# More seven-product row pairs in both feed-forward blocks, with the weight, hidden-state and staging tiles moved into separate pools

A Trainium2 kernel in Tile, reviewed for correctness before it was run.

## The reference

~~~python
import math
import jax, jax.numpy as jnp
from jax import lax
import numpy as np
D_MODEL = 2048
BATCH = 1
SEQ = 256
DEPTH = 1
N_MEM = 256
D_FF = 5632
MIX_WIDTH = D_MODEL
DIFF_WIDTH = MIX_WIDTH // 2
CONV_WIDTH = MIX_WIDTH - DIFF_WIDTH
DIFF_HEADS = 8
DIFF_VDIM = DIFF_WIDTH // DIFF_HEADS
DIFF_QKDIM = DIFF_VDIM // 2
CONV_GROUPS = 8
CONV_K = 31
ROT_DIM = DIFF_QKDIM // 4
ROPE_THETA = 500000.0
XATTN_HEADS = 4
XATTN_HDIM = 128
XATTN_WIDTH = XATTN_HEADS * XATTN_HDIM
Q_BLOCK = 128
EPS = 1e-6
IN_COLS = 3 * DIFF_WIDTH + 2 * CONV_WIDTH
kernel_name = "hybrid_diffattn_conformer_conv_macaron"
def rms_norm(x, g):
    xf = x.astype(jnp.float32)
    y = xf * lax.rsqrt(jnp.mean(xf * xf, axis=-1, keepdims=True) + EPS)
    return (y * g.astype(jnp.float32)).astype(x.dtype)
def layer_norm(x, g, b):
    xf = x.astype(jnp.float32)
    mu = jnp.mean(xf, axis=-1, keepdims=True)
    var = jnp.mean(jnp.square(xf - mu), axis=-1, keepdims=True)
    y = (xf - mu) * lax.rsqrt(var + EPS)
    return (y * g.astype(jnp.float32) + b.astype(jnp.float32)).astype(x.dtype)
def swiglu(h, w_gate, w_up, w_down):
    return (jax.nn.silu(h @ w_gate) * (h @ w_up)) @ w_down
def rope_cos_sin(positions):
    inv_freq = ROPE_THETA ** (-jnp.arange(0, ROT_DIM, 2, dtype=jnp.float32) / ROT_DIM)
    ang = positions.astype(jnp.float32)[..., None] * inv_freq
    return jnp.cos(ang), jnp.sin(ang)
def apply_partial_rope(x, cos, sin):
    cos = cos[:, :, None, None, :]
    sin = sin[:, :, None, None, :]
    xr = x[..., :ROT_DIM].astype(jnp.float32)
    xp = x[..., ROT_DIM:]
    x1, x2 = xr[..., :ROT_DIM // 2], xr[..., ROT_DIM // 2:]
    rot = jnp.concatenate([x1 * cos - x2 * sin, x2 * cos + x1 * sin], axis=-1)
    return jnp.concatenate([rot.astype(x.dtype), xp], axis=-1)
def causal_diff_attention(q, k, v, lam):
    b, s, h, _, d = q.shape
    nblk = s // Q_BLOCK
    scale = 1.0 / math.sqrt(d)
    qb = q.reshape(b, nblk, Q_BLOCK, h, 2, d).transpose(1, 0, 2, 3, 4, 5)
    kpos = jnp.arange(s)
    def one_block(args):
        qi, i = args
        sc = jnp.einsum('bqhcd,bkhcd->bhcqk', qi, k).astype(jnp.float32) * scale
        qpos = i * Q_BLOCK + jnp.arange(Q_BLOCK)
        mask = kpos[None, :] <= qpos[:, None]
        sc = jnp.where(mask, sc, -jnp.inf)
        p = jax.nn.softmax(sc, axis=-1)
        a = p[:, :, 0] - lam * p[:, :, 1]
        return jnp.einsum('bhqk,bkhe->bqhe', a.astype(v.dtype), v)
    out = lax.map(one_block, (qb, jnp.arange(nblk)))
    return out.transpose(1, 0, 2, 3, 4).reshape(b, s, h, v.shape[-1])
def conformer_conv_group(val, gate, conv_w, conv_b, ln_g, ln_b):
    u = val * jax.nn.sigmoid(gate)
    y = lax.conv_general_dilated(
        u, conv_w[:, None, :],
        window_strides=(1,), padding=[(CONV_K - 1, 0)],
        dimension_numbers=('NWC', 'WIO', 'NWC'),
        feature_group_count=CONV_WIDTH)
    y = y + conv_b
    return jax.nn.silu(layer_norm(y, ln_g, ln_b))
def memory_cross_attention(h, mem_h, w_q, w_kv, q_g, k_g, w_o):
    b, s, _ = h.shape
    q = rms_norm((h @ w_q).reshape(b, s, XATTN_HEADS, XATTN_HDIM), q_g)
    kv = mem_h @ w_kv
    k = rms_norm(kv[..., :XATTN_WIDTH].reshape(b, N_MEM, XATTN_HEADS, XATTN_HDIM), k_g)
    v = kv[..., XATTN_WIDTH:].reshape(b, N_MEM, XATTN_HEADS, XATTN_HDIM)
    sc = jnp.einsum('bqhd,bkhd->bhqk', q, k).astype(jnp.float32) * (1.0 / math.sqrt(XATTN_HDIM))
    p = jax.nn.softmax(sc, axis=-1)
    o = jnp.einsum('bhqk,bkhd->bqhd', p.astype(v.dtype), v).reshape(b, s, XATTN_WIDTH)
    return o @ w_o
def setup_inputs(seed: int = 0) -> dict:
    key = jax.random.key(seed)
    ks = iter(jax.random.split(key, 40))
    def nrm(shape, scale):
        return jax.random.normal(next(ks), shape, jnp.float32) * scale
    def gain(shape):
        return 1.0 + 0.02 * jax.random.normal(next(ks), shape, jnp.float32)
    L = DEPTH
    return {
        "x": nrm((BATCH, SEQ, D_MODEL), 1.0),
        "mem": nrm((BATCH, N_MEM, D_MODEL), 1.0),
        "positions": jnp.broadcast_to(jnp.arange(SEQ, dtype=jnp.int32), (BATCH, SEQ)),
        "ffn1_norm_g": gain((L, D_MODEL)),
        "ffn1_w_gate": nrm((L, D_MODEL, D_FF), D_MODEL ** -0.5),
        "ffn1_w_up": nrm((L, D_MODEL, D_FF), D_MODEL ** -0.5),
        "ffn1_w_down": nrm((L, D_FF, D_MODEL), D_FF ** -0.5),
        "mix_norm_g": gain((L, D_MODEL)),
        "w_in": nrm((L, D_MODEL, IN_COLS), D_MODEL ** -0.5),
        "q_norm_g": gain((L, DIFF_QKDIM)),
        "k_norm_g": gain((L, DIFF_QKDIM)),
        "lambda_q1": nrm((L, DIFF_QKDIM), 0.1),
        "lambda_k1": nrm((L, DIFF_QKDIM), 0.1),
        "lambda_q2": nrm((L, DIFF_QKDIM), 0.1),
        "lambda_k2": nrm((L, DIFF_QKDIM), 0.1),
        "diff_head_norm_g": gain((L, DIFF_VDIM)),
        "conv_w": nrm((L, CONV_K, CONV_WIDTH), CONV_K ** -0.5),
        "conv_b": nrm((L, CONV_WIDTH), 0.02),
        "conv_ln_g": gain((L, CONV_WIDTH)),
        "conv_ln_b": nrm((L, CONV_WIDTH), 0.02),
        "w_out": nrm((L, MIX_WIDTH, D_MODEL), MIX_WIDTH ** -0.5),
        "xattn_norm_g": gain((L, D_MODEL)),
        "mem_norm_g": gain((L, D_MODEL)),
        "xattn_w_q": nrm((L, D_MODEL, XATTN_WIDTH), D_MODEL ** -0.5),
        "xattn_w_kv": nrm((L, D_MODEL, 2 * XATTN_WIDTH), D_MODEL ** -0.5),
        "xattn_q_norm_g": gain((L, XATTN_HDIM)),
        "xattn_k_norm_g": gain((L, XATTN_HDIM)),
        "xattn_w_o": nrm((L, XATTN_WIDTH, D_MODEL), XATTN_WIDTH ** -0.5),
        "ffn2_norm_g": gain((L, D_MODEL)),
        "ffn2_w_gate": nrm((L, D_MODEL, D_FF), D_MODEL ** -0.5),
        "ffn2_w_up": nrm((L, D_MODEL, D_FF), D_MODEL ** -0.5),
        "ffn2_w_down": nrm((L, D_FF, D_MODEL), D_FF ** -0.5),
    }
def reference(x, mem, positions,
              ffn1_norm_g, ffn1_w_gate, ffn1_w_up, ffn1_w_down,
              mix_norm_g, w_in, q_norm_g, k_norm_g,
              lambda_q1, lambda_k1, lambda_q2, lambda_k2, diff_head_norm_g,
              conv_w, conv_b, conv_ln_g, conv_ln_b, w_out,
              xattn_norm_g, mem_norm_g, xattn_w_q, xattn_w_kv,
              xattn_q_norm_g, xattn_k_norm_g, xattn_w_o,
              ffn2_norm_g, ffn2_w_gate, ffn2_w_up, ffn2_w_down):
    b, s, _ = x.shape
    cos, sin = rope_cos_sin(positions)
    for l in range(DEPTH):
        x = x + 0.5 * swiglu(rms_norm(x, ffn1_norm_g[l]), ffn1_w_gate[l], ffn1_w_up[l], ffn1_w_down[l])
        h = rms_norm(x, mix_norm_g[l])
        p = h @ w_in[l]
        q = p[..., :DIFF_WIDTH].reshape(b, s, DIFF_HEADS, 2, DIFF_QKDIM)
        k = p[..., DIFF_WIDTH:2 * DIFF_WIDTH].reshape(b, s, DIFF_HEADS, 2, DIFF_QKDIM)
        v = p[..., 2 * DIFF_WIDTH:3 * DIFF_WIDTH].reshape(b, s, DIFF_HEADS, DIFF_VDIM)
        c_val = p[..., 3 * DIFF_WIDTH:3 * DIFF_WIDTH + CONV_WIDTH]
        c_gate = p[..., 3 * DIFF_WIDTH + CONV_WIDTH:]
        q = apply_partial_rope(rms_norm(q, q_norm_g[l]), cos, sin)
        k = apply_partial_rope(rms_norm(k, k_norm_g[l]), cos, sin)
        lambda_init = 0.8 - 0.6 * math.exp(-0.3 * l)
        lam = (jnp.exp(jnp.sum(lambda_q1[l].astype(jnp.float32) * lambda_k1[l].astype(jnp.float32)))
               - jnp.exp(jnp.sum(lambda_q2[l].astype(jnp.float32) * lambda_k2[l].astype(jnp.float32)))
               + lambda_init)
        o_diff = causal_diff_attention(q, k, v, lam)
        o_diff = rms_norm(o_diff, diff_head_norm_g[l]) * (1.0 - lambda_init)
        o_diff = o_diff.reshape(b, s, DIFF_WIDTH)
        o_conv = conformer_conv_group(c_val, c_gate, conv_w[l], conv_b[l], conv_ln_g[l], conv_ln_b[l])
        x = x + jnp.concatenate([o_diff, o_conv], axis=-1) @ w_out[l]
        x = x + memory_cross_attention(rms_norm(x, xattn_norm_g[l]), rms_norm(mem, mem_norm_g[l]),
                                       xattn_w_q[l], xattn_w_kv[l],
                                       xattn_q_norm_g[l], xattn_k_norm_g[l], xattn_w_o[l])
        x = x + 0.5 * swiglu(rms_norm(x, ffn2_norm_g[l]), ffn2_w_gate[l], ffn2_w_up[l], ffn2_w_down[l])
    return x
_drawn_inputs = setup_inputs
def setup_inputs(seed=0):
    import zlib
    import numpy as np
    out = dict(_drawn_inputs(seed))
    spreads = {}
    factors = {'ffn1_norm_g': 5.31,
     'mix_norm_g': 2.916,
     'q_norm_g': 5.829,
     'k_norm_g': 5.052,
     'lambda_q1': 8.0,
     'diff_head_norm_g': 6.2,
     'conv_b': 3.85,
     'conv_ln_g': 6.941,
     'conv_ln_b': 8.0,
     'xattn_norm_g': 8.0,
     'mem_norm_g': 8.0,
     'xattn_q_norm_g': 8.0,
     'xattn_k_norm_g': 8.0,
     'ffn2_norm_g': 8.0}
    for name, (base, spread) in spreads.items():
        noise = np.random.default_rng([zlib.crc32(name.encode()), seed]).standard_normal(out[name].shape)
        drawn = base * np.exp(spread * noise) if base else spread * noise
        out[name] = __import__('jax').numpy.asarray(drawn.astype(out[name].dtype))
    for name, factor in factors.items():
        out[name] = (out[name] * factor).astype(out[name].dtype)
    return out
~~~

## The kernel before

This version passed the check below.

Parts that the change does not touch are left out, as marked.

~~~python
from contextlib import ExitStack
import concourse.bass as bass
import concourse.tile as tile
from concourse import mybir
from concourse.masks import make_identity
F32 = mybir.dt.float32
F32R = mybir.dt.float32r
BF16 = mybir.dt.bfloat16
I32 = mybir.dt.int32
AF = mybir.ActivationFunctionType
ALU = mybir.AluOpType
AX = mybir.AxisListType
PSUM = bass.MemoryType.PSUM
P = 128
D = 2048
DFF = 5632
KD = D // P
EPS = 1e-6
NEG = -1e30
TAPS = 31
START_X = 4
START_S = 7
WARM = 8
AHEAD = 0
RAWS, SPLITS = 3, 7
S_IN = (1, 3)
ORDER_0 = tuple(range(8))
ORDER_IN = (0, 1, 2, 3, 4, 5, 6, 7)
S_DOWN = {4: 2, 3: 1}
ORDER_DOWN = {4: (1, 3, 4, 0, 5, 2, 6, 7), 3: (1, 3, 2, 0, 4, 5)}
QK_PREP, QK_SCALE, HEADS = (1, 1), (2, 1), (4, 2)
G_FFN1, G_MIX, G_XATT, G_MEM, G_FFN2 = 0, 16, 32, 48, 64
C_CONVB, C_LNG, C_LNB, C_DG, C_XQ, C_XK, C_QG, C_KG = 80, 88, 96, 104, 105, 106, 107, 108
NCOL = 109
INV_FREQ = [1.0, 0.1939227432012558, 0.03760603070259094, 0.007292664609849453,
            0.0014142135623842478, 0.00027424818836152554,
            5.3182957344688475e-05, 1.0313385246263351e-05]
MAGIC = 12582912.0
INV_2PI = 0.15915494309189535
TP1 = 6.28125
TP2 = 0.001934051513671875
TP3 = 1.255422830581665e-06
TP4 = 2.430840251310684e-10
PI_LO = 3.1415925
def hybrid_layer(ctx, tc, x, head, xT, mem, memT, pos, convw, bvec, w):
    nc = tc.nc
    V, S, T, G = nc.vector, nc.scalar, nc.tensor, nc.gpsimd
    ctx.enter_context(nc.allow_non_contiguous_dma(reason="positions, one int per partition"))
    const = ctx.enter_context(tc.tile_pool(name="const", bufs=1))
    stat = ctx.enter_context(tc.tile_pool(name="stat", bufs=2))
    xtp = ctx.enter_context(tc.tile_pool(name="xtp", bufs=4))
    xsp = ctx.enter_context(tc.tile_pool(name="xsp", bufs=len(S_IN)))
    accp = ctx.enter_context(tc.tile_pool(name="accp", bufs=1, space=PSUM))
    tpp = ctx.enter_context(tc.tile_pool(name="tpp", bufs=2, space=PSUM))
    ph = {}
    waiting = []
    def later(steps, fn):
# ... lines 58 to 71 left out
    X = [[const.tile([P, 512], F32, name=f"x{tb}{n}") for n in range(4)] for tb in range(2)]
# ... lines 73 to 76 left out
    gT = const.tile([P, NCOL], F32, name="gT")
    V.tensor_copy(out=gT, in_=headsb[:, :NCOL])
    warm = stat.tile([P, 512], BF16, tag="junk", name="warm", bufs=1)
    V.memset(warm, 0.0)
    wps = tpp.tile([P, 512], F32, tag="tp", name="warm_ps")
    for i in range(WARM):
        T.matmul(wps, warm[:, :P], warm, start=True, stop=True)
    ident = const.tile([P, P], F32, name="ident")
    make_identity(nc, ident)
    half = const.tile([P, 16], F32, name="half")
    V.memset(half, -0.5)
    def preload(func):
        t = stat.tile([P, 1], F32, tag="pre", name="pre", bufs=1)
        S.activation(out=t, in_=half[:, 0:1], func=func)
    preload(AF.Silu)
    def col(i):
        return gT[:, i:i + 1]
    def rpow(out, in_, n):
        G.tensor_tensor(out=out, in0=in_, in1=half[:, :n], op=ALU.pow)
    last, first_x = [], []
    def behind(ins):
        order = ExitStack()
        for i in ins:
            order.enter_context(tc.issue_after(i.ins))
        return order
    def behind_last(fn):
        with behind(list(last)):
            fn()
    def weight_tiles():
        wp = ph["w"]
        return (wp.tile([P, 2, 512], F32, tag="raw", name="raw", bufs=4),
                wp.tile([P, 2, 512], F32R, tag="wh", name="wh"),
                wp.tile([P, 2, 512], F32R, tag="wl", name="wl"))
    def split_tiles():
        return (ph["w"].tile([P, 2, 512], F32R, tag="wh", name="wh"),
                ph["w"].tile([P, 2, 512], F32R, tag="wl", name="wl"))
    def split(raw, wh, wl):
        last[:] = [S.copy(out=wh, in_=raw),
                   V.tensor_tensor(out=wl, in0=raw, in1=wh.bitcast(F32), op=ALU.subtract)]
    def proj(stats, srcs, evac, acc=None):
        nj = len(srcs)
        per = 2 if nj == 2 else 4
        nk = len(stats)
        fresh = acc is None
        acc = acc or [[accp.tile([P, 512], F32, tag=f"acc{tb}{j}", name=f"acc{tb}{j}") for j in range(nj)]
               for tb in range(2)]
        for k0 in range(0, nk, per):
            ks = list(range(k0, min(k0 + per, nk)))
            wt = {}
            for j in range(nj):
                for a in range(0, len(ks), 2):
                    rows = stats[ks[a]][3]
                    raw, wh, wl = weight_tiles()
                    nc.sync.dma_start(
                        out=raw, in_=srcs[j][rows * P:(rows + 2) * P, :].rearrange("(c p) n -> p c n", p=P))
                    split(raw, wh, wl)
                    for b in range(2):
                        wt[ks[a] + b, j] = (wh[:, b, :], wl[:, b, :])
            ending = evac is not None and k0 + per >= nk
            for tb in range(2):
                for js in ([[j] for j in range(nj)] if ending else [list(range(nj))]):
                    for k in ks:
                        h, l, i, _ = stats[k]
                        hs = h[:, i, tb * P:(tb + 1) * P]
                        ls = l[:, i, tb * P:(tb + 1) * P]
                        for j in js:
                            T.matmul(acc[tb][j], hs, wt[k, j][0], start=(fresh and k == 0), stop=False)
                            T.matmul(acc[tb][j], hs, wt[k, j][1], start=False, stop=False)
                        for j in js:
                            T.matmul(acc[tb][j], ls, wt[k, j][0], start=False, stop=(ending and k == nk - 1))
                if ending:
                    evac(tb, acc[tb])
            step()
        return acc
    def rows_pair(wsrc, row):
        return wsrc[row * P:(row + 2) * P, :].rearrange("(c p) n -> p c n", p=P)
    def passes(acc, hs, ls, w, start, stop):
        T.matmul(acc, hs, w[0], start=start, stop=False)
        T.matmul(acc, hs, w[1], start=False, stop=False)
        T.matmul(acc, ls, w[0], start=False, stop=stop)
    def quad(parts, srcs, middle, evac, first=False):
        acc = [[accp.tile([P, 512], F32, tag=f"acc{tb}{j}", name=f"acc{tb}{j}") for j in range(2)]
               for tb in range(2)]
        begun = set()
        seven = [i for i, p in enumerate(parts) if p()[4]]
        q = None
        for n, part in enumerate(parts):
            h, l, i0, row, sums = part()
            raw = ph["w"].tile([P, 4, 512], F32, tag="raw", name="raw", bufs=RAWS)
            wa, wb = split_tiles(), split_tiles()
            if first and n == 0:
                for b in range(2):
                    for j in range(2):
                        pos = (0, 1, 3, 2)[2 * b + j]
                        nc.sync.dma_start(out=raw[:, pos, :], in_=srcs[j][(row + b) * P:(row + b + 1) * P, :])
                        t = wa if pos < 2 else wb
                        with behind(first_x):
                            split(raw[:, pos, :], t[0][:, pos % 2, :], t[1][:, pos % 2, :])
                    first_hooks[b]()
            else:
                nc.sync.dma_start(out=raw[:, 0:4:3, :], in_=rows_pair(srcs[0], row))
                nc.sync.dma_start(out=raw[:, 1:3, :], in_=rows_pair(srcs[1], row))
                split(raw[:, 0:2, :], *wa)
                if sums:
                    split(raw[:, 3, :], wb[0][:, 1, :], wb[1][:, 1, :])
                else:
                    split(raw[:, 2:4, :], *wb)
            ev0, ev1, od1, od0 = [tuple(t[:, c, :] for t in w) for w in (wa, wb) for c in range(2)]
            def at(b, tb):
                return [t[:, i0 + b, tb * P:(tb + 1) * P] for t in (h, l)]
            if sums:
                V.tensor_tensor(out=raw[:, 1:3, :], in0=raw[:, 1:3, :], in1=raw[:, 2:4, :], op=ALU.add)
                V.tensor_tensor(out=raw[:, 3, :], in0=raw[:, 3, :], in1=raw[:, 1, :], op=ALU.add)
                V.tensor_tensor(out=raw[:, 0, :], in0=raw[:, 0, :], in1=raw[:, 3, :], op=ALU.add)
                wc, wd = split_tiles(), split_tiles()
                split(raw[:, 1:3, :], *wc)
                split(raw[:, 0:4:3, :], *wd)
                t3, t1, t4, t2 = [tuple(t[:, c, :] for t in w) for w in (wc, wd) for c in range(2)]
                sh, sl = sums
                def s(c):
                    return [t[:, c, :] for t in (sh, sl)]
                if q is None:
                    q = {"p1": tpp.tile([P, 512], F32, tag="tp", name="p1"),
                         "q6": tpp.tile([P, 512], F32, tag="tp", name="q6"),
                         "q57": ph["q"].tile([P, 2, 512], F32, tag="q57", name="q57")}
# ... lines 202 to 228 left out
    def combine(q, pool):
        p1 = pool.tile([P, 512], F32, tag="p1", name="p1s", bufs=1)
        S.copy(out=p1, in_=q["p1"])
        u = pool.tile([P, 512], F32, tag="u", name="us", bufs=1)
        V.tensor_tensor(out=u, in0=q["q6"], in1=p1, op=ALU.subtract)
        vw = pool.tile([P, 2, 512], F32, tag="vw", name="vw", bufs=1)
        V.tensor_tensor(out=vw, in0=q["q57"], in1=u.unsqueeze(1).broadcast_to([P, 2, 512]), op=ALU.add)
        return p1, vw
    def token_sums(pool, bufs, o0, e0, o1, e1):
        s = ph["f"].tile([P, 4, P], F32, tag="sraw", name="sraw", bufs=1)
# ... lines 239 to 242 left out
        sh = pool.tile([P, 4, P], F32R, tag="sh", name="sh", bufs=bufs)
        sl = pool.tile([P, 4, P], F32R, tag="sl", name="sl", bufs=bufs)
        S.copy(out=sh, in_=s)
        V.tensor_tensor(out=sl, in0=s, in1=sh.bitcast(F32), op=ALU.subtract)
        return sh, sl
    def row_sums(raws, g):
        f = ph["f"].tile([P, 2, 256], F32, tag="xsf", name="xsf", bufs=1)
        for c in range(2):
            S.activation(out=f[:, c, :], in_=raws[c], func=AF.Copy, scale=col(g + c))
        return token_sums(xsp, len(S_IN), f[:, 1, 0:P], f[:, 0, 0:P], f[:, 1, P:], f[:, 0, P:])
    def squares(src, ssq, tb, n, junk):
        S.activation(out=junk, in_=src, func=AF.Square, accum_out=ssq[:, tb, n:n + 1])
    def turned(pool, srcs, g0, tags, names, pair=None):
        h = pool.tile([P, 4, 256], F32R, tag=tags[0], name=names[0])
        l = pool.tile([P, 4, 256], F32R, tag=tags[1], name=names[1])
        for a in range(2):
            tp = tpp.tile([P, 2, 256], F32, tag="tp", name="tp")
# ... lines 260 to 268 left out
            if pair:
                pair(a, tp)
        return h, l
    def hi_lo(h, l, raw, g, c):
        return [S.activation(out=h[:, c, :], in_=raw, func=AF.Copy, scale=col(g)),
                V.scalar_tensor_tensor(out=l[:, c, :], in0=raw, scalar=col(g), in1=h[:, c, :].bitcast(F32),
                                       op0=ALU.mult, op1=ALU.subtract)]
    def rstd_of(ssq, name):
        ms = stat.tile([P, 2], F32, tag="ms", name="ms_" + name)
        V.tensor_reduce(out=ms, in_=ssq, axis=AX.X, op=ALU.add)
        V.tensor_scalar(out=ms, in0=ms, scalar1=1.0 / D, scalar2=EPS, op0=ALU.mult, op1=ALU.add)
        r = stat.tile([P, 2], F32, tag="rstd", name="rstd_" + name)
        rpow(r, ms, 2)
        return r
    class Norm:
        def __init__(self, g0, name, sums=()):
# ... lines 285 to 287 left out
            self.ssq = stat.tile([P, 2, 4], F32, tag="ssq", name="ssq_" + name)
        def sq(self, tb, n):
            junk = stat.tile([P, 512], BF16, tag="junk", name="junk", bufs=1)
# ... lines 291 to 298 left out
        def parts(self, order, seven):
            return [lambda i=i: (*(self.grp[i // 2] or (None, None)), 2 * (i % 2), 2 * i,
                                 i in seven and self.sums.get(i, True)) for i in order]
        def finish(self):
            self.r = rstd_of(self.ssq, self.name)
        def stats(self):
            return LazyStats(self)
        def rs(self, tb):
            return self.r[:, tb:tb + 1]
    class LazyStats:
        def __init__(self, norm):
            self.norm = norm
        def __len__(self):
            return KD
        def __getitem__(self, k):
            h, l = self.norm.grp[k // 4] if self.norm.grp[k // 4] else (None, None)
            return (h, l, k % 4, k)
    def after_x(norm, tb, n):
        norm.sq(tb, n)
        if tb == 1:
            later(1 if n % 2 == 0 else 2, lambda: norm.turn(n))
            if n == 3:
                later(2, norm.finish)
    def ffn(norm, wg, wu, wd, groups, done):
        with tc.tile_pool(name="wf", bufs=SPLITS, reuse_waits="tile") as wf, \
                tc.tile_pool(name="ffn", bufs=2, reuse_waits="tile") as fp, \
                tc.tile_pool(name="qp", bufs=1, space=PSUM) as qp:
            ph.update(w=wf, f=fp, q=qp)
            c0 = 0
            for gi, ng in enumerate(groups):
                hts, hsums, hold = {}, {}, {}
                s_down = S_DOWN[ng]
                for c in range(c0, c0 + ng):
                    hts[c] = (fp.tile([P, 4, 256], F32R, tag="hth", name="hth", bufs=max(groups)),
                              fp.tile([P, 4, 256], F32R, tag="htl", name="htl", bufs=max(groups)))
                    start = norm is n1 and c == 0
                    sevens = () if start else S_IN
                    rest = {}
                    def middle(q, rest=rest):
                        p1, vw = combine(q, fp)
                        y = fp.tile([P, 512], F32, tag="y", name="ys", bufs=1)
                        V.tensor_tensor(out=y, in0=vw[:, 0, :], in1=q["q57"][:, 1, :], op=ALU.add)
                        rest.update({(0, 0): (p1, ALU.add), (0, 1): (vw[:, 0, :], ALU.add),
                                     (1, 0): (vw[:, 1, :], ALU.subtract), (1, 1): (y, ALU.add)})
                    def evac(tb, acc, c=c, rest=rest, end=(c == c0 + ng - 1), pairs=(c - c0 < s_down)):
                        acc = list(acc)
                        for j in range(2):
                            if rest:
                                t = fp.tile([P, 512], F32, tag="full", name="full")
                                V.tensor_tensor(out=t, in0=acc[j], in1=rest[tb, j][0], op=rest[tb, j][1])
                                acc[j] = t
                        s = fp.tile([P, 512], F32, tag="s", name="s")
                        S.activation(out=s, in_=acc[0], func=AF.Silu, scale=norm.rs(tb))
                        h = fp.tile([P, 512], F32, tag="h", name="h", bufs=4)
                        V.scalar_tensor_tensor(out=h, in0=acc[1], scalar=norm.rs(tb), in1=s,
                                               op0=ALU.mult, op1=ALU.mult)
                        def turn():
                            tp = tpp.tile([P, 4, P], F32, tag="tp", name="tp")
                            for i in range(4):
                                T.transpose(tp[:, i, :], h[:, i * P:(i + 1) * P], ident)
                            hh = hts[c][0][:, :, tb * P:(tb + 1) * P]
                            S.copy(out=hh, in_=tp)
                            V.tensor_tensor(out=hts[c][1][:, :, tb * P:(tb + 1) * P], in0=tp,
                                            in1=hh.bitcast(F32), op=ALU.subtract)
                            if pairs:
                                if tb == 0:
                                    hold[c] = fp.tile([P, 2, 2, P], F32, tag="hold", name="hold", bufs=1)
                                f = hold[c]
                                S.copy(out=f[:, tb], in_=tp[:, 0:2, :])
                                if tb:
                                    hsums[c] = token_sums(fp, max(S_DOWN.values()), f[:, 0, 1, :], f[:, 0, 0, :],
                                                          f[:, 1, 1, :], f[:, 1, 0, :])
                        later(2 if end else 7, turn)
                    quad(norm.parts(ORDER_0 if start else ORDER_IN, sevens),
                         [wg[:, c * 512:(c + 1) * 512], wu[:, c * 512:(c + 1) * 512]], middle, evac, first=start)
                final = gi == len(groups) - 1
                for n0 in (0, 2):
                    def middle(q, n0=n0):
                        p1, vw = combine(q, fp)
                        for tb, j, t, f in ((0, 0, p1, 0.5), (0, 1, vw[:, 0, :], 0.5), (1, 0, vw[:, 1, :], -0.5),
                                            (1, 1, vw[:, 0, :], 0.5), (1, 1, q["q57"][:, 1, :], 0.5)):
                            xt = X[tb][n0 + j]
                            V.scalar_tensor_tensor(out=xt, in0=t, scalar=f, in1=xt, op0=ALU.mult, op1=ALU.add)
                    def evac(tb, acc, n0=n0):
                        for j in range(2):
                            xt = X[tb][n0 + j]
                            V.scalar_tensor_tensor(out=xt, in0=acc[j], scalar=0.5, in1=xt,
                                                   op0=ALU.mult, op1=ALU.add)
                            if final:
                                done(tb, n0 + j)
                    parts = [lambda c=c0 + i // 2, a=i % 2, i=i: (*hts[c], 2 * a, c * 4 + 2 * a,
                                                                  a == 0 and i // 2 < s_down and hsums[c])
                             for i in ORDER_DOWN[ng]]
                    quad(parts, [wd[:, n * 512:(n + 1) * 512] for n in (n0, n0 + 1)], middle, evac)
                c0 += ng
    n1 = Norm(G_FFN1, "f1", S_IN)
    n1.grp = [(xtp.tile([P, 4, 256], F32R, tag="xh", name=f"xh_f1{n}"),
               xtp.tile([P, 4, 256], F32R, tag="xl", name=f"xl_f1{n}")) for n in range(4)]
    def start_row(k, raw):
        h, l = n1.grp[k // 4]
        return hi_lo(h, l, raw, G_FFN1 + k, k % 4)
    def start_pair(i, tile_):
        raw = tile_.rearrange("p (c t) -> p c t", c=2)
# ... lines 402 to 416 left out
    for i, spot in enumerate(((1, 2), (0, 1), (1, 1), (0, 0), (1, 0), None), 2):
        def pair(i=i, spot=spot):
            start_pair(i, X[spot[0]][spot[1]] if spot else
                       ph["f"].tile([P, 512], F32, tag="xraw", name="xraw", bufs=1))
# ... lines 421 to 426 left out
    posi = const.tile([P, 2], I32, name="posi")
    cw = const.tile([P, TAPS * 8], F32, name="cw")
    mask = const.tile([P, P], BF16, name="mask")
    identb = const.tile([P, P], BF16, name="identb")
    onesm = const.tile([P, P], F32, name="onesm")
    qcol = const.tile([P, 3], F32, name="qcol")
    dcol = const.tile([P, 1], F32, name="dcol")
    xqcol = const.tile([P, 1], F32, name="xqcol")
    nlam = const.tile([P, 1], F32, name="nlam")
    ropeA = const.tile([P, 2, 2, 16], F32, name="ropeA")
    ropeB = const.tile([P, 2, 2, 16], F32, name="ropeB")
# ... lines 438 to 454 left out
    def constants_b():
        bv = ph["f"].tile([P, 384], F32, name="bv", bufs=1)
        nc.sync.dma_start(out=bv, in_=bvec.broadcast_to([P, 384]))
        lm = stat.tile([P, 2, 64], F32, tag="cs", name="lm", bufs=1)
        b4 = bv[:, :256].rearrange("p (a b d) -> p a b d", a=2, b=2)
        V.tensor_tensor(out=lm, in0=b4[:, :, 0, :], in1=b4[:, :, 1, :], op=ALU.mult)
        ls = stat.tile([P, 2], F32, tag="ms", name="ls")
        V.tensor_reduce(out=ls, in_=lm, axis=AX.X, op=ALU.add)
        le = stat.tile([P, 2], F32, tag="le", name="le", bufs=1)
# ... lines 464 to 466 left out
        pf = stat.tile([P, 2], F32, tag="pf", name="pf", bufs=1)
        V.tensor_copy(out=pf, in_=posi)
        ang = stat.tile([P, 2, 8], F32, tag="ang", name="ang", bufs=1)
        for i, f in enumerate(INV_FREQ):
            V.tensor_scalar(out=ang[:, :, i], in0=pf, scalar1=f, scalar2=None, op0=ALU.mult)
        def small_tile(nm):
            return stat.tile([P, 2, 8], F32, tag="rp_" + nm, name="rp_" + nm, bufs=1)
# ... lines 474 to 488 left out
        nearest(k2, ang, INV_2PI)
        for c in (TP1, TP2, TP3):
            less(k2, c)
        V.tensor_scalar(out=ang, in0=ang, scalar1=PI_LO, scalar2=-PI_LO, op0=ALU.min, op1=ALU.max)
        sn, cs_ = small_tile("sn"), small_tile("cs")
        S.activation(out=sn, in_=ang, func=AF.Sin)
        V.tensor_scalar(out=kl, in0=ang, scalar1=-1.0, scalar2=None, op0=ALU.mult)
        V.tensor_tensor(out=kl, in0=kl, in1=ang, op=ALU.min)
        V.tensor_scalar(out=kl, in0=kl, scalar1=1.5707963267948966, scalar2=None, op0=ALU.add)
        S.activation(out=cs_, in_=kl, func=AF.Sin)
        for qk in range(2):
            g = bv[:, 256 + 64 * qk:256 + 64 * qk + 16]
            for tb in range(2):
                for hf in range(2):
                    gs = g[:, hf * 8:(hf + 1) * 8]
                    go = g[:, (1 - hf) * 8:(2 - hf) * 8]
                    V.tensor_tensor(out=ropeA[:, tb, qk, hf * 8:(hf + 1) * 8], in0=cs_[:, tb, :], in1=gs,
                                    op=ALU.mult)
                    V.scalar_tensor_tensor(out=ropeB[:, tb, qk, hf * 8:(hf + 1) * 8], in0=sn[:, tb, :],
                                           scalar=(1.0 if hf else -1.0), in1=go, op0=ALU.mult, op1=ALU.mult)
    later(10, lambda: behind_last(constants_a))
    later(11, lambda: behind_last(constants_b))
    n2 = Norm(G_MIX, "mix")
    ffn(n1, w["ffn1_w_gate"], w["ffn1_w_up"], w["ffn1_w_down"], (4, 4, 3),
        lambda tb, n: after_x(n2, tb, n))
    mids = ctx.enter_context(ExitStack())
    ph["w"] = mids.enter_context(tc.tile_pool(name="wm", bufs=5, reuse_waits="tile"))
    memp = mids.enter_context(tc.tile_pool(name="memp", bufs=1, reuse_waits="tile"))
    atp = mids.enter_context(tc.tile_pool(name="atp", bufs=2, space=PSUM))
    mgrp = [None] * 4
    mssq = const.tile([P, 2, 4], F32, name="mssq")
    mem_r = []
    def mem_group(n):
        m = ph["w"].tile([P, 2, 512], F32, tag="raw", name="memraw", bufs=4)
        nc.sync.dma_start(out=m, in_=mem[:, n * 512:(n + 1) * 512].rearrange("(b p) n -> p b n", p=P))
        for tb in range(2):
            junk = stat.tile([P, 512], BF16, tag="junk", name="junk", bufs=1)
            squares(m[:, tb, :], mssq, tb, n, junk)
        raw = ph["w"].tile([P, 4, 256], F32, tag="raw", name="rawm", bufs=4)
        nc.sync.dma_start(out=raw, in_=memT[n])
        mgrp[n] = (memp.tile([P, 4, 256], F32R, name=f"mh{n}"), memp.tile([P, 4, 256], F32R, name=f"ml{n}"))
        for c in range(4):
            hi_lo(*mgrp[n], raw[:, c, :], G_MEM + 4 * n + c, c)
        if n == 3:
            msm = stat.tile([P, 2], F32, tag="ms", name="msm")
            V.tensor_reduce(out=msm, in_=mssq, axis=AX.X, op=ALU.add)
            V.tensor_scalar(out=msm, in0=msm, scalar1=1.0 / D, scalar2=EPS, op0=ALU.mult, op1=ALU.add)
            r = const.tile([P, 2], F32, name="mem_rstd")
            rpow(r, msm, 2)
            mem_r.append(r)
    for n in range(4):
        later(6 + 6 * n, lambda n=n: mem_group(n))
    kmT = memp.tile([P, 4, 256], F32, name="kmT")
    vm = [memp.tile([P, 512], F32, name=f"vm{tb}") for tb in range(2)]
    def mstats():
        return [(mgrp[k // 4][0], mgrp[k // 4][1], k % 4, k) for k in range(KD)]
    w_in, w_out, w_kv = w["w_in"], w["w_out"], w["xattn_w_kv"]
    def wcols(wt, c):
        return wt[:, c * 512:(c + 1) * 512]
    n3 = Norm(G_XATT, "xa")
    with tc.tile_pool(name="mix", bufs=1, reuse_waits="tile") as mp:
        uT = [mp.tile([P, 4, 30 + 256], F32, name=f"uT{c}") for c in range(2)]
        y = mp.tile([P, 8, 256], F32, name="y")
        vt = [[mp.tile([P, 512], F32, name=f"v{tb}{c}") for c in range(2)] for tb in range(2)]
        for c in range(2):
            G.memset(uT[c][:, :, 0:30], 0.0)
        later(5, lambda: behind_last(lambda: preload(AF.Sigmoid)))
        for c in range(2):
            def evac(tb, acc, c=c):
                s = mp.tile([P, 512], F32, tag="s", name="s")
                S.activation(out=s, in_=acc[0], func=AF.Sigmoid, scale=n2.rs(tb))
                u = mp.tile([P, 512], F32, tag="u", name="u", bufs=2)
                V.scalar_tensor_tensor(out=u, in0=acc[1], scalar=n2.rs(tb), in1=s, op0=ALU.mult, op1=ALU.mult)
                def turn():
                    tp = tpp.tile([P, 4, P], F32, tag="tp", name="tp")
# ... lines 564 to 574 left out
        def qk_prep(tb, qk, ms):
            sq = mp.tile([P, 16, 64], F32, tag="s", name="sq")
            S.activation(out=sq, in_=qk.rearrange("p a g d -> p (a g) d"), func=AF.Square)
            V.tensor_reduce(out=ms[:, tb, :], in_=sq, axis=AX.X, op=ALU.add)
            rot = mp.tile([P, 2, 8, 16], F32, tag="u", name="rot", bufs=2)
            rot2 = mp.tile([P, 2, 8, 16], F32, tag="u", name="rot2", bufs=2)
            A = ropeA[:, tb].unsqueeze(2).broadcast_to([P, 2, 8, 16])
            B = ropeB[:, tb].unsqueeze(2).broadcast_to([P, 2, 8, 16])
# ... lines 583 to 586 left out
        def k_scale(qks, ms, rq):
            h = mp.tile([P, 2, 16], F32, tag="nh", name="nh", bufs=1)
            t = mp.tile([P, 2, 16], F32, tag="nt", name="nt", bufs=1)
# ... lines 590 to 602 left out
        def head_steps(c, hl, qks, rqa):
            h = 4 * c + hl
            st = {}
            def a():
                tp = tpp.tile([P, 2, 256], F32, tag="tp", name="tp")
# ... lines 608 to 611 left out
                qkT = mp.tile([P, 3, 256], F32, tag="qkT", name="qkT", bufs=2)
# ... lines 613 to 615 left out
            def b():
                qkT = st["qkT"]
                s4 = mp.tile([P, 2, 2], F32, tag="s4", name="s4", bufs=2)
                nb = mp.tile([P, 2, 2], F32, tag="nb", name="nb", bufs=2)
                pr = []
                for tb in range(2):
                    nkey = (tb + 1) * P
                    sc = atp.tile([P, 2, 256], F32, tag="at", name="sc")
                    for j in range(2):
                        T.matmul(sc[:, j, :nkey], qkT[:, j, tb * P:(tb + 1) * P], qkT[:, 2, :nkey],
                                 start=True, stop=False)
                        T.matmul(sc[:, j, tb * P:nkey], identb, mask, start=False, stop=True)
                    V.tensor_reduce(out=nb[:, tb, :], in_=sc[:, :, :nkey], axis=AX.X, op=ALU.max, negate=True)
                    rq = rqa[:, tb, 2 * hl:2 * hl + 2]
                    V.tensor_tensor(out=nb[:, tb, :], in0=nb[:, tb, :], in1=rq, op=ALU.mult)
                    p = mp.tile([P, 2, nkey], F32, tag=f"p{tb}", name=f"p{tb}", bufs=2)
# ... lines 632 to 635 left out
                rec = mp.tile([P, 2, 2], F32, tag="rec", name="rec", bufs=4)
                V.reciprocal(out=rec, in_=s4)
                cc = mp.tile([P, 2], F32, tag="cc", name="cc", bufs=2)
# ... lines 639 to 644 left out
            def c_():
                pr = st["p"]
                tp = tpp.tile([P, 3, P], F32, tag="tp", name="tp")
# ... lines 648 to 650 left out
                aT = mp.tile([P, 3, P], F32, tag="aT", name="aT", bufs=1)
                S.copy(out=aT, in_=tp)
                st["aT"] = aT
            def d_():
                aT, rec = st["aT"], st["rec"]
                av = atp.tile([P, 2, P], F32, tag="at", name="av")
# ... lines 657 to 660 left out
                os = mp.tile([P, 2], F32, tag="os", name="os", bufs=2)
                o = mp.tile([P, 2, P], F32, tag="o", name="o", bufs=1)
                S.copy(out=o, in_=av)
                osq = mp.tile([P, P], BF16, tag="osq", name="osq", bufs=1)
# ... lines 665 to 668 left out
                ro = mp.tile([P, 2], F32, tag="ro", name="ro", bufs=2)
# ... lines 670 to 674 left out
            def e():
                o = st["o"]
                if hl == 0:
                    och[c] = (xtp.tile([P, 4, 256], F32R, tag="xh", name=f"oh{c}"),
                              xtp.tile([P, 4, 256], F32R, tag="xl", name=f"ol{c}"))
                oh, ol = och[c]
                tp = tpp.tile([P, 256], F32, tag="tp", name="tp")
# ... lines 682 to 684 left out
                V.scalar_tensor_tensor(out=ol[:, hl, :], in0=tp, scalar=dcol, in1=oh[:, hl, :].bitcast(F32),
                                       op0=ALU.mult, op1=ALU.subtract)
            return [a, b, c_, d_, e]
        def heads(c, qks, rqa, first):
            for hl in range(4):
                for i, fn in enumerate(head_steps(c, hl, qks, rqa)):
                    later(first + hl + i, fn)
        for c in range(2):
            qks = {}
            rq = mp.tile([P, 2, 16], F32, tag="rq", name="rq", bufs=2)
            ms = mp.tile([P, 2, 16], F32, tag="qms", name="qms", bufs=1)
            def evac(tb, acc, c=c, qks=qks, rq=rq, ms=ms):
                qk = mp.tile([P, 2, 8, 64], F32, tag="qk", name="qk", bufs=2)
# ... lines 698 to 707 left out
        def km_evac(tb, acc):
            km = mp.tile([P, 4, P], F32, tag="u", name="km", bufs=2)
            S.activation(out=km.rearrange("p h d -> p (h d)"), in_=acc[0], func=AF.Copy,
                         scale=mem_r[0][:, tb:tb + 1])
            sq = mp.tile([P, 4, P], F32, tag="s", name="ksq")
            S.activation(out=sq, in_=km, func=AF.Square)
            ms = mp.tile([P, 4], F32, tag="kms", name="kms", bufs=2)
            V.tensor_reduce(out=ms, in_=sq, axis=AX.X, op=ALU.add)
            V.tensor_scalar(out=ms, in0=ms, scalar1=1.0 / P, scalar2=EPS, op0=ALU.mult, op1=ALU.add)
            rk = mp.tile([P, 4], F32, tag="rk", name="rk", bufs=2)
            rpow(rk, ms, 4)
            V.tensor_tensor(out=km, in0=km, in1=rk.unsqueeze(2).broadcast_to([P, 4, P]), op=ALU.mult)
            def turn():
                tp = tpp.tile([P, 4, P], F32, tag="tp", name="tp")
# ... lines 722 to 726 left out
        def add_x(n0, last):
            def evac(tb, acc):
                for j in range(2):
                    xt = X[tb][n0 + j]
                    V.tensor_tensor(out=xt, in0=acc[j], in1=xt, op=ALU.add)
                    if last:
                        after_x(n3, tb, n0 + j)
            return evac
        def out_proj(grps, k0, n0, evac, acc=None):
            kst = [(grps[k // 4][0], grps[k // 4][1], k % 4, k0 + k) for k in range(4 * len(grps))]
            return proj(kst, [wcols(w_out, n0), wcols(w_out, n0 + 1)], evac, acc=acc)
        out_proj([och[0]], 0, 0, add_x(0, False))
        open_acc = out_proj([och[0]], 0, 2, None)
# ... lines 740 to 750 left out
        pm = tpp.tile([P, 1, 256], F32, tag="tp", name="pm")
# ... lines 752 to 763 left out
        pv = tpp.tile([P, 2, 2], F32, tag="tp", name="pv")
        for tb in range(2):
            T.matmul(pv[:, tb, 0:1], vsum[0][:, tb * P:(tb + 1) * P], onesm[:, 0:1], start=True, stop=True)
        var = mp.tile([P, 2], F32, name="var")
        V.tensor_scalar(out=var, in0=pv[:, :, 0], scalar1=EPS, scalar2=None, op0=ALU.add)
        rln = mp.tile([P, 2], F32, name="rln")
        rpow(rln, var, 2)
        V.tensor_scalar(out=rln, in0=rln, scalar1=1024.0, scalar2=None, op0=ALU.mult)
        rb = tpp.tile([P, 1, 256], F32, tag="tp", name="rb")
        for tb in range(2):
            dg = mp.tile([P, P], F32, tag="dg", name="dg", bufs=1)
# ... lines 775 to 780 left out
        for a in range(2):
# ... lines 782 to 786 left out
            ch = xtp.tile([P, 4, 256], F32R, tag="xh", name=f"ch{a}")
            cl = xtp.tile([P, 4, 256], F32R, tag="xl", name=f"cl{a}")
# ... lines 789 to 795 left out
        out_proj(cgrp, 8, 2, add_x(2, True))
    n4 = Norm(G_FFN2, "f2", S_IN)
    with tc.tile_pool(name="xa", bufs=1, reuse_waits="tile") as ap:
        ph["f"] = ap
        qT = ap.tile([P, 4, 256], F32, name="qT")
        rq = [ap.tile([P, 4], F32, name=f"rxq{tb}") for tb in range(2)]
        def q_evac(tb, acc):
            q = ap.tile([P, 4, P], F32, tag="q", name="q", bufs=2)
            S.activation(out=q.rearrange("p h d -> p (h d)"), in_=acc[0], func=AF.Copy, scale=n3.rs(tb))
            sq = ap.tile([P, 4, P], F32, tag="sq", name="qsq", bufs=2)
            S.activation(out=sq, in_=q, func=AF.Square)
            ms = ap.tile([P, 4], F32, tag="ms", name="qms", bufs=2)
# ... lines 808 to 810 left out
            def turn():
                tp = tpp.tile([P, 4, P], F32, tag="tp", name="tp")
# ... lines 813 to 818 left out
        def scores(h2):
            for tb in range(2):
                sc = atp.tile([P, 2, 256], F32, tag="at", name="sc")
# ... lines 822 to 824 left out
                nb = ap.tile([P, 2], F32, tag="nb", name="nb", bufs=2)
                r = rq[tb][:, 2 * h2:2 * h2 + 2]
                V.tensor_reduce(out=nb, in_=sc, axis=AX.X, op=ALU.max, negate=True)
                V.tensor_tensor(out=nb, in0=nb, in1=r, op=ALU.mult)
                p = ap.tile([P, 2, 256], F32, tag="p", name="p", bufs=4)
                s = ap.tile([P, 2], F32, tag="s", name="s", bufs=2)
# ... lines 831 to 833 left out
                rec = ap.tile([P, 2], F32, tag="rec", name="rec", bufs=2)
# ... lines 835 to 839 left out
        def p_turn(h):
            tp = tpp.tile([P, 2, 256], F32, tag="tp", name="tp")
# ... lines 842 to 845 left out
            pT = ap.tile([P, 2, 256], F32, tag="pT", name="pT", bufs=4)
# ... lines 847 to 856 left out
        oh = xtp.tile([P, 4, 256], F32R, tag="xh", name="oxh")
        ol = xtp.tile([P, 4, 256], F32R, tag="xl", name="oxl")
        for h in range(4):
            av = atp.tile([P, 256], F32, tag="at", name="av")
# ... lines 861 to 865 left out
        def add_x2(n0):
            def evac(tb, acc):
                for j in range(2):
                    xt = X[tb][n0 + j]
                    V.tensor_tensor(out=xt, in0=acc[j], in1=xt, op=ALU.add)
                    after_x(n4, tb, n0 + j)
            return evac
        for n0 in (0, 2):
            proj(xst, [wcols(w["xattn_w_o"], n0), wcols(w["xattn_w_o"], n0 + 1)], add_x2(n0))
    mids.close()
    out = w["out"]
    def store(tb, n):
        nc.sync.dma_start(out=out[tb * P:(tb + 1) * P, n * 512:(n + 1) * 512], in_=X[tb][n])
    ffn(n4, w["ffn2_w_gate"], w["ffn2_w_up"], w["ffn2_w_down"], (4, 4, 3), store)
_WEIGHTS = ["ffn1_w_gate", "ffn1_w_up", "ffn1_w_down", "w_in", "w_out", "xattn_w_q", "xattn_w_kv",
            "xattn_w_o", "ffn2_w_gate", "ffn2_w_up", "ffn2_w_down"]
def kernel(**inputs):
    import numpy as np
    import concourse.bacc as bacc
    from concourse.bass_utils import run_bass_kernel_spmd
    a = {k: np.ascontiguousarray(v)[0] for k, v in inputs.items()}
    def rows_of(m, c):
        return np.ascontiguousarray(m.T.reshape(-1, c, P, 256).transpose(0, 2, 1, 3))
    rows = [a["ffn1_norm_g"], a["mix_norm_g"], a["xattn_norm_g"], a["mem_norm_g"], a["ffn2_norm_g"],
            a["conv_b"], a["conv_ln_g"], a["conv_ln_b"], a["diff_head_norm_g"],
# ... lines 891 to 905 left out
    aps = {n: nc.dram_tensor(n, v.shape, mybir.dt.from_np(v.dtype), kind="ExternalInput").ap()
           for n, v in arrays.items()}
    aps["out"] = nc.dram_tensor("out", (256, D), F32, kind="ExternalOutput").ap()
    with tile.TileContext(nc) as tc, ExitStack() as ctx:
        hybrid_layer(ctx, tc, aps["x"], aps["head"], aps["xT"], aps["mem"], aps["memT"], aps["pos"], aps["convw"], aps["bvec"], aps)
    r = run_bass_kernel_spmd(nc, [arrays], core_ids=[0])
    return r.results[0]["out"].reshape(1, 256, D)
~~~

## The change

The change uses the seven-product block multiplication on three of eight row pairs of the gate/up product. In the down product it uses it on three pairs of a four-chunk group and two of a three-chunk group. `ORDER_DOWN` is reordered so that these pairs alternate with ordinary ones. Raw weights, split weights and hidden states get pools of their own, so that the next phase can take over their memory sooner. The `h` staging tile drops from four buffers to two to help pay for the extra sum tiles.

~~~diff
--- before.py
+++ after.py
@@ -21,14 +21,14 @@
 START_X = 4
 START_S = 7
 WARM = 8
 AHEAD = 0
-RAWS, SPLITS = 3, 7
-S_IN = (1, 3)
+RAWS, SPLITS, H_BUFS = 3, 7, 2
+S_IN = (1, 3, 5)
 ORDER_0 = tuple(range(8))
 ORDER_IN = (0, 1, 2, 3, 4, 5, 6, 7)
-S_DOWN = {4: 2, 3: 1}
-ORDER_DOWN = {4: (1, 3, 4, 0, 5, 2, 6, 7), 3: (1, 3, 2, 0, 4, 5)}
+S_DOWN = {4: 3, 3: 2}
+ORDER_DOWN = {4: (1, 3, 0, 5, 2, 6, 4, 7), 3: (1, 3, 0, 4, 2, 5)}
 QK_PREP, QK_SCALE, HEADS = (1, 1), (2, 1), (4, 2)
 G_FFN1, G_MIX, G_XATT, G_MEM, G_FFN2 = 0, 16, 32, 48, 64
 C_CONVB, C_LNG, C_LNB, C_DG, C_XQ, C_XK, C_QG, C_KG = 80, 88, 96, 104, 105, 106, 107, 108
 NCOL = 109
@@ -102,15 +102,12 @@
     def behind_last(fn):
         with behind(list(last)):
             fn()
     def weight_tiles():
-        wp = ph["w"]
-        return (wp.tile([P, 2, 512], F32, tag="raw", name="raw", bufs=4),
-                wp.tile([P, 2, 512], F32R, tag="wh", name="wh"),
-                wp.tile([P, 2, 512], F32R, tag="wl", name="wl"))
+        return ph["raw"].tile([P, 2, 512], F32, tag="raw", name="raw"), *split_tiles()
     def split_tiles():
-        return (ph["w"].tile([P, 2, 512], F32R, tag="wh", name="wh"),
-                ph["w"].tile([P, 2, 512], F32R, tag="wl", name="wl"))
+        return (ph["wh"].tile([P, 2, 512], F32R, tag="wh", name="wh"),
+                ph["wl"].tile([P, 2, 512], F32R, tag="wl", name="wl"))
     def split(raw, wh, wl):
         last[:] = [S.copy(out=wh, in_=raw),
                    V.tensor_tensor(out=wl, in0=raw, in1=wh.bitcast(F32), op=ALU.subtract)]
     def proj(stats, srcs, evac, acc=None):
@@ -161,9 +158,9 @@
         seven = [i for i, p in enumerate(parts) if p()[4]]
         q = None
         for n, part in enumerate(parts):
             h, l, i0, row, sums = part()
-            raw = ph["w"].tile([P, 4, 512], F32, tag="raw", name="raw", bufs=RAWS)
+            raw = ph["raw"].tile([P, 4, 512], F32, tag="raw", name="raw")
             wa, wb = split_tiles(), split_tiles()
             if first and n == 0:
                 for b in range(2):
                     for j in range(2):
@@ -321,17 +318,19 @@
                 later(2, norm.finish)
     def ffn(norm, wg, wu, wd, groups, done):
         with tc.tile_pool(name="wf", bufs=SPLITS, reuse_waits="tile") as wf, \
                 tc.tile_pool(name="ffn", bufs=2, reuse_waits="tile") as fp, \
+                tc.tile_pool(name="ht", bufs=max(groups), reuse_waits="tile") as hp, \
+                tc.tile_pool(name="wfr", bufs=RAWS, reuse_waits="tile") as wfr, \
                 tc.tile_pool(name="qp", bufs=1, space=PSUM) as qp:
-            ph.update(w=wf, f=fp, q=qp)
+            ph.update(raw=wfr, wh=wf, wl=wf, f=fp, q=qp)
             c0 = 0
             for gi, ng in enumerate(groups):
                 hts, hsums, hold = {}, {}, {}
                 s_down = S_DOWN[ng]
                 for c in range(c0, c0 + ng):
-                    hts[c] = (fp.tile([P, 4, 256], F32R, tag="hth", name="hth", bufs=max(groups)),
-                              fp.tile([P, 4, 256], F32R, tag="htl", name="htl", bufs=max(groups)))
+                    hts[c] = (hp.tile([P, 4, 256], F32R, tag="hth", name="hth"),
+                              hp.tile([P, 4, 256], F32R, tag="htl", name="htl"))
                     start = norm is n1 and c == 0
                     sevens = () if start else S_IN
                     rest = {}
                     def middle(q, rest=rest):
@@ -348,9 +347,9 @@
                                 V.tensor_tensor(out=t, in0=acc[j], in1=rest[tb, j][0], op=rest[tb, j][1])
                                 acc[j] = t
                         s = fp.tile([P, 512], F32, tag="s", name="s")
                         S.activation(out=s, in_=acc[0], func=AF.Silu, scale=norm.rs(tb))
-                        h = fp.tile([P, 512], F32, tag="h", name="h", bufs=4)
+                        h = fp.tile([P, 512], F32, tag="h", name="h", bufs=H_BUFS)
                         V.scalar_tensor_tensor(out=h, in0=acc[1], scalar=norm.rs(tb), in1=s,
                                                op0=ALU.mult, op1=ALU.mult)
                         def turn():
                             tp = tpp.tile([P, 4, P], F32, tag="tp", name="tp")
@@ -365,9 +364,9 @@
                                     hold[c] = fp.tile([P, 2, 2, P], F32, tag="hold", name="hold", bufs=1)
                                 f = hold[c]
                                 S.copy(out=f[:, tb], in_=tp[:, 0:2, :])
                                 if tb:
-                                    hsums[c] = token_sums(fp, max(S_DOWN.values()), f[:, 0, 1, :], f[:, 0, 0, :],
+                                    hsums[c] = token_sums(hp, max(S_DOWN.values()), f[:, 0, 1, :], f[:, 0, 0, :],
                                                           f[:, 1, 1, :], f[:, 1, 0, :])
                         later(2 if end else 7, turn)
                     quad(norm.parts(ORDER_0 if start else ORDER_IN, sevens),
                          [wg[:, c * 512:(c + 1) * 512], wu[:, c * 512:(c + 1) * 512]], middle, evac, first=start)
@@ -511,21 +510,22 @@
     n2 = Norm(G_MIX, "mix")
     ffn(n1, w["ffn1_w_gate"], w["ffn1_w_up"], w["ffn1_w_down"], (4, 4, 3),
         lambda tb, n: after_x(n2, tb, n))
     mids = ctx.enter_context(ExitStack())
-    ph["w"] = mids.enter_context(tc.tile_pool(name="wm", bufs=5, reuse_waits="tile"))
     memp = mids.enter_context(tc.tile_pool(name="memp", bufs=1, reuse_waits="tile"))
+    for kind, bufs in (("wh", 5), ("raw", 4), ("wl", 5)):
+        ph[kind] = mids.enter_context(tc.tile_pool(name="m" + kind, bufs=bufs, reuse_waits="tile"))
     atp = mids.enter_context(tc.tile_pool(name="atp", bufs=2, space=PSUM))
     mgrp = [None] * 4
     mssq = const.tile([P, 2, 4], F32, name="mssq")
     mem_r = []
     def mem_group(n):
-        m = ph["w"].tile([P, 2, 512], F32, tag="raw", name="memraw", bufs=4)
+        m = ph["raw"].tile([P, 2, 512], F32, tag="raw", name="memraw")
         nc.sync.dma_start(out=m, in_=mem[:, n * 512:(n + 1) * 512].rearrange("(b p) n -> p b n", p=P))
         for tb in range(2):
             junk = stat.tile([P, 512], BF16, tag="junk", name="junk", bufs=1)
             squares(m[:, tb, :], mssq, tb, n, junk)
-        raw = ph["w"].tile([P, 4, 256], F32, tag="raw", name="rawm", bufs=4)
+        raw = ph["raw"].tile([P, 4, 256], F32, tag="raw", name="rawm")
         nc.sync.dma_start(out=raw, in_=memT[n])
         mgrp[n] = (memp.tile([P, 4, 256], F32R, name=f"mh{n}"), memp.tile([P, 4, 256], F32R, name=f"ml{n}"))
         for c in range(4):
             hi_lo(*mgrp[n], raw[:, c, :], G_MEM + 4 * n + c, c)
~~~

## The check

The check is the build for the chip, then a run in the instruction-level simulator with its race detector on. The run must end, and the outputs must be finite and agree with the reference within bounds. The ways it can end:

A. it passes
B. a data race: two accesses to the same memory (SBUF, PSUM or DRAM) that nothing orders, a PSUM bank conflict among them
C. a semaphore race: a wait that different increments can meet, or an increment or clear that is not ordered with a wait and can change what the wait sees
D. deadlock or hang: instructions wait on each other for ever, whether the build finds the cycle, the simulator stops, or the run times out
E. NaN or inf turns up in an output or on the way
F. wrong values: finite, but they differ from the reference by more than the check allows
G. a read of memory that was never written or still holds another tile's data, or an access out of bounds
H. the build refuses the kernel: no space, an operand or instruction that the hardware rules do not allow, or a check of the builder such as low-precision accumulation
I. the chip stops the program with an error

## The review, before the run

**SBUF space (least trusted).** Per partition, `xsp` grows from 8 to 12 KiB and the hidden sums from 8 to 12 KiB, while `h` falls from 8 to 4 KiB. The net is +4 KiB in the feed-forward phases. An estimate for ffn1 after the change:

- wh/wl: 56 KiB
- raw: 24 KiB
- `hp`: 32 + 12 KiB
- `fp`: about 31.5 KiB
- `xtp`: 32 KiB
- `xsp`: 12 KiB
- const and stat: about 22 KiB

That is about 221.5 KiB plus `headsb`, whose size and home are not shown. The Trainium skill's SBUF page gives 224 KiB active and about 208 KiB after the descriptor scratch. By the same count the passing version was already near 217.5 KiB, so the scratch must be reduced in the hidden setup.

The mix phase also gains 4 KiB through `xsp`, with nothing given back. It holds `memp` at 40 KiB, weights at 56 KiB and visible `mix` tiles at about 57.5 KiB. The total is near 219.5 KiB before any hidden convolution temporaries. It appears to fit, but with little room.

**PSUM banks.** Four `acc` banks, two `tp` and two for `q57` make eight, unchanged. In the middle phases `atp` takes the place of `q57`.

**`tp` slots held by `p1` and `q6`.** Both slots are now held from part 1 to part 5 in the gate/up product. In the down product they are held over positions 2 to 6 (four chunks) or 2 to 4 (three).

- With the step taken at the end of a part, as in `proj`, `later(2 if end else 7, turn)` puts a normal turn after part 5, once `middle` has read the pair.
- The last chunk's turn lands after down part 0, before position 2.
- `n2.turn(1)` and `n4.turn(3)` also fall after part 0.
- Even a turn traced inside the window would not close a cycle. Parts 1, 3 and 5 need only groups 0 to 2, which are already built, and ready matmuls may pass a waiting transpose.

**Order and existence of sums.** `seven = [... if p()[4]]` calls every part at quad start, so `hsums[c]` must already exist.

- With `S_DOWN[4] = 3`, the latest is `c0+2`, filled during quad `c0+3`.
- With `S_DOWN[3] = 2`, the latest is `c0+1`, filled during quad `c0+2`.
- The end chunk never needs sums, because `i // 2 < s_down` stops first. Its hidden states are first used at position 5 (or 3).

For ffn2, pair 5 comes from `turn(2)`, which runs in the step right after the evacuation, while `ph["f"]` is still `ap`. The tags it needs there already serve pairs 1 and 3.

**First and last parts.** Every order starts and ends with an ordinary part. All four accumulators are therefore started by a full product, and the final stop and `evac` take the same path as before. No two seven-product parts are adjacent. One needs four of the seven split slots.

**`h` with two buffers.** Each quad writes two `h` tiles. Both are transposed at step 7, before the next quad's `evac` at part 7. The end chunk's pair is consumed early in the down quad. Two slots suffice, without a cycle.

**Three sum buffers.** A group makes at most three `sh`/`sl` pairs in `hp`. The next group's first pair is traced after both down quads. `xsp` holds three for `n1`, then three for `n4` after `n1`'s last read.

**Pool changes.** `ph["raw"]`, `ph["wh"]` and `ph["wl"]` are set for both phases, and each visible `ph["w"]` use is replaced. Tile shapes and buffer counts in the middle phase are the same (5, 4, 5). All new pools keep `reuse_waits="tile"`, and tile dependencies order reuse.

**Start-up.** Pair 5 is staged in `X[0][0]`, which is later reloaded with x. If its row sums were deferred past that load, the values would be wrong. The code is hidden, but pair 3 already uses `X[0][1]` in the same way.

**Uninitialised reads.** The unwritten half of `wb` in a seven-product part is `od1`, which the seven-product branch replaces with sums, as before.

**Numerics.** One more pair takes the sums and differences. In fp32 with hi/lo splitting this adds only slightly to the rounding.

Chances: A 73%, B 2%, C 1%, D 5%, E 1%, F 5%, G 2%, H 10%, I 1%.

Forecast: A

## The result

The version passed the check. It also gave the right result on a Trainium2 chip.

## Which parts matter

Each of these was run through the same check:

- the change without its part at lines 369 to 517 (from `hsums[c] = token_sums(fp, max(S_DOWN.values()), f[:, 0, 1, :], f[:, 0,`) of the kernel before: was refused by the build ("AssertionError: assertion failed: !self.released /   line 909, in kernel: hybrid_layer(ctx, tc, aps["x"], aps["head"], aps["xT"], aps["mem"], aps["memT"], aps["pos"], aps["convw"], aps["bvec"], aps) /   line 567, in hybrid_layer: proj(n2.stats(), [wcols(w_in, 8 + c), wcols(w_in, 6 + c)], evac)")

## Why

**Every user of the old pool key moved together.** `weight_tiles` and `split_tiles` now read `ph["raw"]`, `ph["wh"]` and `ph["wl"]`. `ffn` sets them with `ph.update(raw=wfr, wh=wf, wl=wf, f=fp, q=qp)`. The middle phase sets them again in `for kind, bufs in (("wh", 5), ("raw", 4), ("wl", 5)):`.

The run without the part at lines 369 to 517 decides this place. That part holds the three new pools as well as the `hsums` line. Without it the three keys still name pools that `ffn` has closed. The build then stops with "assertion failed: !self.released" at `proj(n2.stats(), ...)`, the first projection after the first feed-forward block. The error comes while the code is traced, so it says nothing about slots, or about moving the sums from `fp` to `hp`.

**Sums exist before they are asked for.** `quad` evaluates `p()[4]` for all parts at its start, so `hsums[c]` must already be filled.
- With `S_DOWN[4]` = 3, the last needed chunk is `c0+2`. Its turn is due seven steps after its evacuation, inside quad `c0+3` if one step closes each part.
- With `S_DOWN[3]` = 2, the last is `c0+1`, turned inside quad `c0+2`.
- One more in either entry would ask for the end chunk, whose turn is due two steps later, after the down quad has started. The lookup would fail while building (not run).

**The sum buffers follow the counts.** `max(S_DOWN.values())` and `len(S_IN)` both become 3. Suppose `hp` kept two sum slots. In code order the holder, `hsums[c0]`, is filled first, and the waiter, `hsums[c0+2]`, comes later. The holder is read in both down quads. The first down quad needs the waiter at position 6, and the second needs accumulators (`bufs=1`) that the first has not released. That is a slot deadlock (not run).

**The part orders.** In `(1, 3, 0, 5, 2, 6, 4, 7)` the seven-product parts 0, 2 and 4 stand at positions 2, 4 and 6. In `(1, 3, 0, 4, 2, 5)` parts 0 and 2 stand at 2 and 4. Each order names every part once, and begins and ends with an ordinary part. The end chunk first appears at position 5 or 3, after its turn.

**Two `h` slots.** Each gate/up quad writes two `h` tiles. Counting one step at the end of each part, seven steps from part 7 end after part 5 of the next quad. Those transposes are thus traced before the next `evac`, at part 7. The same count places the turn after part 5, the last seven-product part, where `p1` and `q6` stop holding both `tp` slots.

**Pair 5 in the second block.** It belongs to group 2, whose turn is due one step after its evacuation, so `sums` holds tiles by part 5. Had the entry still been the placeholder `True`, `sh, sl = sums` would have failed (not run).

**Space.** The sums add 8 KiB per partition and `h` gives back 4. The build accepted the total.

**Not settled.** `step`, the end of `quad` and `Norm.turn` are left out, so the step counts rest on the pattern in `proj`. No run shows whether four `h` buffers would have fitted, or whether the pool order was needed.

## On a chip

This version also gave the right result on a Trainium2 chip, so correctness is not left to the simulator alone for the inputs run. PSUM bank conflicts are among what the check's race detector looks for. They matter on silicon because, as the Trainium skill's PSUM page says, colliding reads near the edge of the overlap window can return wrong data even without an error. No speed figure is shown.

## The review in hindsight

The forecast was right. The deciding step was counting steps and positions rather than trusting the new constants: "the latest is `c0+2`, filled during quad `c0+3`", and for `h`, "Both are transposed at step 7, before the next quad's `evac` at part 7". Its line that "`ph["raw"]`, `ph["wh"]` and `ph["wl"]` are set for both phases" named the point on which the run with a part left out fails.

The space totals, about 221.5 KiB and about 217.5 KiB for the passing version, included guessed const and stat sizes, and the home of `headsb` was unknown. The conclusion that "the scratch must be reduced in the hidden setup" does not need those guesses. In the passing version the printed tiles of `wf`, `ffn`, `xtp` and `xsp` and the eight `X` tiles already come to about 211.5 KiB, above the page's 208. No printed line shows how the room was made. For the change itself the firmer argument was the difference, which the review also gave: 8 KiB more for sums, 4 KiB less for `h`, on top of a version known to build. That leaves the unknown free space as the risk, which is why this was fairly named the least trusted place.

The review also took from `proj` that `quad` takes one step per part. It said so with "With the step taken at the end of a part, as in `proj`", which was the right way to state it.

## What to carry to other kernels

When a shared pool handle is split into several, check that every later phase rebinds every new key before its first use. Here, leaving the rebinding out made the build refuse a tile from a released pool. When a constant raises how many tiles live at once, trace each buffer count that depends on it, and the step at which each new tile is first produced and last read. For space, count the change against a version that is known to build, and treat an absolute total over partly unknown tiles as an estimate.
